# A change to a kernel

A Trainium2 kernel in raw Bass. Each change is traced through the code before it is run; then its result is given, and at the end why.

## The inputs

From the reference program:

~~~python
D_MODEL = 1024
BATCH = 1
SEQ = 1024
DEPTH = 2
DEC_BATCH = 1
DEC_SEQ = 32
PAST_LEN = 2048
CHUNK = 64
EPS = 1e-6
DH = 64
H_A = D_MODEL // (2 * DH)
A_W = H_A * DH
H_I = 8
D_I = 64
K_TOP = 256
QBLK = 64
N_BUCKETS = 32
T5_MAX_DIST = 1024
DK_B = 128
DV_B = 128
H_B = D_MODEL // (2 * DV_B)
B_KW = H_B * DK_B
B_VW = H_B * DV_B
H_C = D_MODEL // DH
C_W = H_C * DH
C_BACK = 8
C_WIN = C_BACK * CHUNK
REL_CLIP = 128
D_FF = ((-(-8 * D_MODEL // 3) + 255) // 256) * 256
N_EVEN = (DEPTH + 1) // 2
N_ODD = DEPTH // 2
EVEN_SIZES = (A_W, A_W, A_W, H_I * D_I, D_I, H_I, B_KW, B_KW, B_VW, B_VW)
EVEN_IN = sum(EVEN_SIZES)
kernel_name = "hybrid_streaming_dsa_hgrn2_chunkband"
F32 = jnp.float32
_drawn_inputs = setup_inputs
def setup_inputs(seed: int = 0) -> dict:
    key = jax.random.key(seed)
    ks = jax.random.split(key, 26)
    def nrm(k, shape, s):
        return jax.random.normal(k, shape, F32) * s
    c_buf = min(C_WIN, PAST_LEN)
    return {
        "x_prompt": nrm(ks[0], (BATCH, SEQ, D_MODEL), 1.0),
        "x_sample": nrm(ks[1], (DEC_BATCH, DEC_SEQ, D_MODEL), 1.0),
        "c_prompt": nrm(ks[2], (BATCH, D_MODEL), 1.0),
        "c_sample": nrm(ks[3], (DEC_BATCH, D_MODEL), 1.0),
        "cache_a_k": nrm(ks[4], (N_EVEN, DEC_BATCH, PAST_LEN, H_A, DH), 1.0),
        "cache_a_v": nrm(ks[5], (N_EVEN, DEC_BATCH, PAST_LEN, H_A, DH), 1.0),
        "cache_a_kidx": nrm(ks[6], (N_EVEN, DEC_BATCH, PAST_LEN, D_I), 1.0),
        "state_b": nrm(ks[7], (N_EVEN, DEC_BATCH, H_B, DK_B, DV_B), 0.5),
        "cache_c_k": nrm(ks[8], (N_ODD, DEC_BATCH, c_buf, H_C, DH), 1.0),
        "cache_c_v": nrm(ks[9], (N_ODD, DEC_BATCH, c_buf, H_C, DH), 1.0),
        "w_ada": nrm(ks[10], (DEPTH, D_MODEL, 6 * D_MODEL), 0.3 * D_MODEL ** -0.5),
        "b_ada": nrm(ks[11], (DEPTH, 6 * D_MODEL), 0.02),
        "norm_mix": 1.0 + nrm(ks[12], (DEPTH, D_MODEL), 0.05),
        "norm_ffn": 1.0 + nrm(ks[13], (DEPTH, D_MODEL), 0.05),
        "norm_final": 1.0 + nrm(ks[14], (D_MODEL,), 0.05),
        "w_in_even": nrm(ks[15], (N_EVEN, D_MODEL, EVEN_IN), D_MODEL ** -0.5),
        "w_out_even": nrm(ks[16], (N_EVEN, A_W + B_VW, D_MODEL), (A_W + B_VW) ** -0.5),
        "t5_table": nrm(ks[17], (N_BUCKETS, H_A), 0.5),
        "lb_logits": nrm(ks[18], (N_EVEN + 1, B_KW), 0.5),
        "norm_b_out": 1.0 + nrm(ks[19], (N_EVEN, B_VW), 0.05),
        "w_in_odd": nrm(ks[20], (N_ODD, D_MODEL, 3 * C_W), D_MODEL ** -0.5),
        "w_out_odd": nrm(ks[21], (N_ODD, C_W, D_MODEL), C_W ** -0.5),
        "rel_table_c": nrm(ks[22], (N_ODD, 2 * REL_CLIP + 1, H_C), 0.5),
        "w_ffn_gate": nrm(ks[23], (DEPTH, D_MODEL, D_FF), D_MODEL ** -0.5),
        "w_ffn_up": nrm(ks[24], (DEPTH, D_MODEL, D_FF), D_MODEL ** -0.5),
        "w_ffn_down": nrm(ks[25], (DEPTH, D_FF, D_MODEL), D_FF ** -0.5),
    }
def setup_inputs(seed=0):
    import zlib
    import numpy as np
    out = dict(_drawn_inputs(seed))
    spreads = {}
    factors = {'cache_a_k': 5.438,
     'cache_a_v': 4.295,
     'cache_a_kidx': 4.522,
     'cache_c_k': 5.286,
     'cache_c_v': 4.239,
     'norm_ffn': 4.753,
     't5_table': 8.0,
     'norm_b_out': 8.0,
     'rel_table_c': 7.034}
    for name, (base, spread) in spreads.items():
        noise = np.random.default_rng([zlib.crc32(name.encode()), seed]).standard_normal(out[name].shape)
        drawn = base * np.exp(spread * noise) if base else spread * noise
        out[name] = __import__('jax').numpy.asarray(drawn.astype(out[name].dtype))
    for name, factor in factors.items():
        out[name] = (out[name] * factor).astype(out[name].dtype)
    return out
~~~

## The kernel

This version passes the check below. Parts that the changes do not touch are left out, as marked.

~~~python
import math
from contextlib import ExitStack
import numpy as np
import concourse.bass as bass
from concourse import mybir
F32 = mybir.dt.float32
I32 = mybir.dt.int32
I16 = mybir.dt.int16
BF16 = mybir.dt.bfloat16
F32R = mybir.dt.float32r
ACT = mybir.ActivationFunctionType
ALU = mybir.AluOpType
AX_X = mybir.AxisListType.X
P = 128
D = 1024
KD = D // P
T = 1024
S = 32
N = T + S
# ... lines 20 to 27 left out
KF = FF // P
# ... lines 29 to 31 left out
THIRD = N // 3
# ... lines 33 to 48 left out
    def sb(self, name, shape, dt=F32):
        return self.stack.enter_context(self.nc.sbuf_tensor(name, shape, dt))
    def ps(self, name, shape, dt=F32):
        return self.stack.enter_context(self.nc.psum_tensor(name, shape, dt))
    def sem(self, name):
        self.sems.append(self.nc.alloc_semaphore(name))
        return self.sems[-1]
# ... lines 56 to 67 left out
        self.hi, self.lo = m.sb(f"{name}_hi", shape, F32R), m.sb(f"{name}_lo", shape, F32R)
    def rest(self, at):
        return self.hi[at].bitcast(F32)
def passes(pe, out, w_hi, w_lo, hi, lo, start, stop, onto=False):
# ... lines 72 to 77 stand in the diff
    return last
ADA_GROUP = 4
# ... lines 80 to 86 left out
PLAIN_PARTS = [p for p in range(len(TRUNK_PARTS)) if p not in SEVENTHS]
PLAIN_FIRST = {p: sum(TRUNK_PARTS[q] for q in PLAIN_PARTS if q < p) for p in PLAIN_PARTS}
# ... lines 89 to 94 stand in the diff
UP_FIRST, DOWN_FIRST = KD // 2, KD // 2 + KF
M1, M2, M3, M4, M5, M6, M7, B12 = range(1, 9)
# ... lines 97 to 106 left out
RING, RING_WIDE = 6, 8
# ... lines 108 to 111 left out
class TrunkPlan:
    def __init__(self, last):
        self.units = [("out", j, 0, KD) for j in range(KD // 2)] + [("up", f, 0, KD) for f in range(KF)]
        for first, nk in zip(PART_FIRST, TRUNK_PARTS):
            self.units += [("down", j, first, nk) for j in range(KD // 2)]
        end = len(self.units)
# ... lines 118 to 124 left out
        self.events, u, order = [], DOWN_FIRST, []
        while u < len(self.units):
# ... lines 127 to 149 left out
            elif u == end - 1:
                for t in range(2):
                    self.events += [("mm", u, t), ("end", u, t)]
                a, b = u + 1, u + 2
                self.events += [("sum", 0, 0), ("inverse", 0, 0), ("mm", u, 2), ("sum", 0, 1), ("spread", 0, 0), ("norm", 0, 0)]
                self.events += [("inverse", 0, 1), ("end", u, 2), ("mm", a, 0), ("spread", 0, 1), ("sum", 0, 2), ("norm", 0, 1)]
                self.events += [("end", a, 0), ("mm", b, 0), ("end", b, 0), ("mm", a, 1), ("spread", 0, 2), ("norm", 0, 2)]
# ... lines 157 to 163 stand in the diff
        self.step = {at: s for s, at in enumerate(steps)}
        self.last_step = {u: s for s, (u, t) in enumerate(steps)}
        self.steps = steps
        self.product_no = {at: n for n, at in enumerate(order)}
        self.bank, self.free_after, self.read_no, self.copy_no = {}, {}, {}, {}
# ... lines 169 to 204 left out
        self.slot_no = {at: i for i, at in enumerate(self.slots)}
        self.last_slot = {u: i for i, (u, _) in enumerate(self.slots)}
        self.place, self.before, held, narrow, wide = [], [], {}, 0, 0
        for i, (u, n) in enumerate(self.slots):
# ... lines 209 to 214 left out
            else:
                to, narrow, wide = narrow % RING, narrow + 1, wide + (u >= end)
            self.place.append(to)
            self.before.append(held.get(to))
            held[to] = i
# ... lines 220 to 226 stand in the diff
QUAD = 4 * KH * HALF
AHEAD = 6
class TrunkPlaces:
    def __init__(self, base, top):
        sums, kept, raw, ring = 2 * 4 * KH * P, 6 * 4 * HALF, 2 * 8 * KD * P, RING * 8 * KH * P
        after = base + 14 * QUAD
# ... lines 233 to 237 left out
        self.end = after + sums + kept + raw + ring
class WeightsAhead:
# ... lines 240 to 243 left out
        self.raw = [nc.alloc_sbuf_tensor_at(f"{name}_raw{b}", [P, 2 * KD * P], F32, offset=places.raw + 8 * KD * P * b) for b in range(2)]
        self.hi = nc.alloc_sbuf_tensor_at(f"{name}_ring_hi", [P, RING, KH * P], F32R, offset=places.ring)
        self.lo = nc.alloc_sbuf_tensor_at(f"{name}_ring_lo", [P, RING, KH * P], F32R, offset=places.ring + 4 * RING * KH * P)
# ... lines 247 to 251 left out
    def loads(self, sp):
        for u in range(2):
            for a in range(2):
                sp.dma_start(self.raw[u][:].rearrange("p (a k n) -> p a k n", a=2, k=KD)[:, a], self.w[2 * u + a]).then_inc(self.w_in[u], 16)
# ... lines 256 to 268 left out
def trunk_phase(nc, io, l, x, c, places, early, mix_stored, next_pair=None, samples_stored=None):
    last = l == 1
    plan = TrunkPlan(last)
    units, events = plan.units, plan.events
# ... lines 273 to 276 left out
    with Tools(nc) as m:
# ... lines 278 to 300 left out
        h_hi_t, h_lo_t = at("h_hi", [P, KD, N], F32R, 0), at("h_lo", [P, KD, N], F32R, 4 * QUAD)
        tmp = [at(f"tmp{b}", [P, THIRD], F32, 8 * QUAD + 4 * THIRD * b) for b in range(3)]
        value = [at(f"value{b}", [P, THIRD], F32, 8 * QUAD + 4 * THIRD * (3 + b)) for b in range(3)]
        wide_hi = at("wide_hi", [P, 2, KH * P], F32R, 9 * QUAD)
        wide_lo = at("wide_lo", [P, 2, KH * P], F32R, 9 * QUAD + 8 * KH * P)
        raw, ring_hi, ring_lo = early.raw, early.hi, early.lo
# ... lines 307 to 322 left out
        pair = [m.ps(f"{name}_acc{b}", [P, 2, 512]) for b in range(4)]
# ... lines 324 to 326 left out
        w_hi, w_ready, combined, mid, step_done = (
            m.sem(f"{name}_{s}") for s in ("w_hi", "w_ready", "combined", "mid", "step"))
        src_in = [[m.sem(f"{name}_src_in{b}{half}") for half in range(2)] for b in range(4)]
        eps_set, src_hi, src_ready = (m.sem(f"{name}_{s}") for s in ("eps", "src_hi", "src_ready"))
        x_in = [m.sem(f"{name}_x_in{j}") for j in range(UP_FIRST)]
# ... lines 332 to 351 left out
            m.sem(f"{name}_{s}") for s in ("added", "squared", "summed", "ssq", "root", "inverse"))
        scaled, h_hi, h_ready = (m.sem(f"{name}_{s}") for s in ("scaled", "h_hi", "h_ready"))
# ... lines 354 to 359 stand in the diff
        def blocks_view(tile):
            return tile[:].rearrange("p (a k n) -> p a k n", a=2, k=KD)
        def wide_view(tile):
            return tile[:].rearrange("p (k n) -> p k n", k=KD)
# ... lines 364 to 373 left out
        def weights_ready(eng, i):
            if i >= AHEAD:
                eng.wait_ge(w_ready, i + 1 - AHEAD)
# ... lines 377 to 391 left out
        def slot_free(eng, i):
# ... lines 393 to 404 left out
            elif u < SEVEN:
                eng.wait_ge(pair_done, pair_no(2 + n // 2, u - UP_FIRST, n % 2))
# ... lines 407 to 409 left out
            else:
                eng.wait_ge(step_done, plan.last_step[u] + 1)
# ... lines 412 to 428 left out
        def part_over(eng, p):
# ... lines 430 to 432 left out
            else:
                eng.wait_ge(step_done, plan.last_step[u] + 1)
# ... lines 435 to 453 left out
        def mixed(eng, p, q, h):
            eng.wait_ge(eighth_mix, 6 * place_no(p) + 2 * [M5, M6, M4].index(q) + h + 1)
# ... lines 456 to 530 left out
        def _(sp):
            def weights(u):
                kind, j, first, nk = units[u]
# ... lines 534 to 539 stand in the diff
                    elif kind == "down":
                        src_w, dst = io["w_down"][l][2 * j + a][:, first:first + nk, :], raw[b][:, raw_half(u, nk)[a]].rearrange("p (k n) -> p k n", k=nk)
                    elif kind == "tok":
                        half = slice(a * KD // 2, (a + 1) * KD // 2)
                        to, of = divmod(TOK_WIDE * j, 512)
# ... lines 545 to 580 left out
        def _(pool):
# ... lines 582 to 663 left out
            for i in range(plan.slot_no[DOWN_FIRST, 0], len(plan.slots)):
                u, n = plan.slots[i]
                kind, j, first, nk = units[u]
# ... lines 667 to 697 left out
        def _(pe):
# ... lines 699 to 719 left out
            def block_sums(b):
                pe.wait_ge(out_summed, add_no(UP_FIRST - 1, b, 1) + 1)
# ... lines 722 to 821 left out
                done.then_inc(product_done, 1)
            def matmuls(u, t):
# ... lines 824 to 839 stand in the diff
                lo, hi = THIRDS[t]
                p = PART_FIRST.index(first) if kind == "down" else None
                of_hi, of_lo = (part_hi[p], part_lo[p]) if kind == "down" else (h_hi_t, h_lo_t)
                for a in range(2):
                    for k in range(nk):
# ... lines 845 to 849 left out
                        if a == 0 and kind == "z" and j == 0:
                            pe.wait_ge(h_ready, KD * t + k + 1)
                        w_hi_v, w_lo_v = (v[:, P * (k % KH):P * (k % KH) + P] for v in slot(u, n))
                        done = passes(pe, pair[s % 3][:, a, 0:THIRD], w_hi_v, w_lo_v, of_hi[:, k, lo:hi], of_lo[:, k, lo:hi],
                                      k == 0, k == nk - 1)
# ... lines 855 to 860 stand in the diff
                    if t == 2:
                        pe.wait_ge(summed, 2)
# ... lines 863 to 889 left out
            for what, u, t in events:
                if what == "mm":
# ... lines 892 to 897 stand in the diff
                    spread_inverses(t)
        @block.scalar
        def _(act):
# ... lines 901 to 923 left out
            def upper(product, k):
                if product in (M1, M2, B12, M3):
                    h, first = plain(product)
                    act.wait_ge(unit_ready, unit_no(h, first + k) + 1)
                    if product == M2 and k == 0:
                        act.wait_ge(out_done, 4 * UP_FIRST)
# ... lines 930 to 947 left out
                act.activation(quad[product][0][:, k], source[product][:, k], ACT.Copy).then_inc(quad_hi, 1)
# ... lines 949 to 958 left out
            def cast_slot(i):
# ... lines 960 to 963 left out
                if u in plan.split_no:
# ... lines 965 to 969 left out
                    act.activation(slot(u, to)[0][:, 0:own.shape[-1]], own, ACT.Copy).then_inc(act_hi, 1)
# ... lines 971 to 975 left out
                act.activation(slot(u, to)[0], factor_of(u, to), ACT.Copy).then_inc(act_hi, 1)
            def keep_m1(f):
# ... lines 978 to 985 left out
                act.activation(values_of(f)[0][:], pair_of(f, 0)[:, :, 0:BLOCK], ACT.Copy).then_inc(m1_kept[b], 1)
            def keep_m5(f):
# ... lines 988 to 991 left out
                act.activation(values_of(f)[2][:], pair_of(f, 3)[:, :, 0:BLOCK], ACT.Copy).then_inc(m5_kept[b], 1)
# ... lines 993 to 1008 left out
            def part_half(p, k):
                if k == 0:
                    place_free(act, p)
                act.wait_ge(part_in[k], 16 * (PLAIN_PARTS.index(p) + 1))
                act.activation(part_hi[p][:, k], part_raw[p][:, k], ACT.Copy).then_inc(part_upper, 1)
            def eighth_half(p, product):
# ... lines 1015 to 1024 left out
                act.activation(eighth_hi[p, product][:], eighth_raw[p, product][:], ACT.Copy).then_inc(eighth_upper, 1)
# ... lines 1026 to 1043 left out
            def squares(u, t):
                kind, j, first, nk = units[u]
# ... lines 1046 to 1055 left out
                    else:
                        act.activation(total[t][:], x[:, 0, lo:hi], ACT.Square).then_inc(squared, 1)
# ... lines 1058 to 1070 stand in the diff
                                  ).then_inc(stored[r], 16)
                    return copies + 1
                lo, hi = THIRDS[t]
                for a in range(2):
# ... lines 1075 to 1077 left out
                    done = act.activation(value[r][:], pair[s % 3][:, a, 0:THIRD], ACT.Copy)
                done.then_inc(copied, 1)
                act.wait_ge(copied, n + 1)
                for a in range(2):
# ... lines 1082 to 1087 stand in the diff
                               ).then_inc(root, 1)
            def upper_halves(t):
# ... lines 1090 to 1098 left out
            for b in range(4):
                for k in range(KD):
                    if b and k % KH == 0:
                        act.wait_ge(src_in[b][k // KH], 16)
                    act.activation(mix_hi[:, k, BLOCK * b:BLOCK * b + BLOCK], mix_tile(b, k), ACT.Copy).then_inc(src_hi, 1)
# ... lines 1104 to 1174 left out
            for what, u, t in events:
                if what == "end":
                    kind = units[u][0]
                    if u in plan.squared:
                        squares(u, t)
                    elif kind in ("z", "tok"):
                        copies = outputs(u, t, copies)
# ... lines 1182 to 1187 stand in the diff
                    upper_halves(t)
            for r in range(min(copies, 3)):
                act.wait_ge(stored[r], 16 * ((copies - r + 2) // 3))
        @block.vector
        def _(dve):
# ... lines 1193 to 1330 left out
            def eighth_rest(p, product, h):
                dve.wait_ge(eighth_upper, 7 * place_no(p) + DOWN_ORDER.index(product) + 1)
# ... lines 1333 to 1342 left out
            def seventh_residual(u, product):
                j, bank = units[u][1], pair[plan.bank[u, product]]
# ... lines 1345 to 1359 left out
            def residual(u, t):
                kind, j, first, nk = units[u]
                s = plan.step[u, t]
                dve.wait_ge(step_done, s + 1)
# ... lines 1364 to 1387 left out
            def lower_half(t, k):
# ... lines 1389 to 1395 left out
                done.then_inc(h_ready, 1)
            def norm(t):
# ... lines 1398 to 1400 left out
                for k in range(KD):
                    if KD * t + k >= 3:
                        dve.wait_ge(h_ready, KD * t + k - 2)
                    for lo, hi, s in THIRD_SPANS[t]:
                        own = slice(lo - THIRD * t, hi - THIRD * t)
                        done = dve.scalar_tensor_tensor(out=tmp[(KD * t + k) % 3][:, own], in0=x[:, k, lo:hi],
                                                        scalar=gain[:, k, s:s + 1], in1=pair[3][:, t % 2, own],
# ... lines 1408 to 1410 left out
                        lower_half(t, k - 1)
# ... lines 1412 to 1417 stand in the diff
            def scale(k, t):
                lo, hi = THIRDS[t]
                dve.wait_ge(spread, t + 1)
                dve.scalar_tensor_tensor(out=x[:, k, lo:hi], in0=x[:, k, lo:hi], scalar=gain[:, k:k + 1],
                                         in1=pair[3][:, t % 2, 0:THIRD], op0=ALU.mult, op1=ALU.mult).then_inc(scaled, 1)
# ... lines 1423 to 1523 left out
SAMPLE_KEYS = PAST + S
SAMPLE_AT = score_offset(TILES)
def choosing(m, score, mask_sample_dram, room):
    rows = [(P, score_offset(i), P * (i + 1)) for i in range(2, TILES)] + [(S, SAMPLE_AT, SAMPLE_KEYS)]
# ... lines 1528 to 1539 left out
        for j, (p, at, width) in enumerate(rows):
# ... lines 1541 to 1546 left out
    def choose(dve):
# ... lines 1548 to 1573 left out
        for j, (p, at, width) in enumerate(rows):
# ... lines 1575 to 1588 left out
        for i in range(2):
            end = score_offset(i + 1)
            dve.memset(score[:, score_offset(i):end], 0.0).then_inc(masked, 1)
            dve.wait_ge(masked, R + 1 + i)
            dve.memset(score[0:CHUNK, end - CHUNK:end], MASKED)
    def store(sp):
        sp.wait_ge(masked, R)
        sp.dma_start(mask_sample_dram, score[0:S, SAMPLE_AT:SAMPLE_AT + SAMPLE_KEYS]).then_inc(stored, 16)
# ... lines 1597 to 1602 left out
class FrontPlan:
    def __init__(self):
        pairs = [tuple(FRONT_CHUNKS[n:n + 2]) for n in range(0, Z0_CHUNKS, 2)]
        units = [("z", p) for p in pairs]
        self.units = units[:7] + [("tok", 2), ("tok", 3)] + units[7:] + [("tok", 0), ("tok", 1)]
        self.steps = [(u, "z", a, t) for t in range(3) for u in range(2) for a in range(2)]
        for u, (kind, what) in enumerate(self.units):
# ... lines 1610 to 1616 stand in the diff
        self.first_step = {u: s for s, (u, _, _, _) in reversed(list(enumerate(self.steps)))}
        self.index = []
# ... lines 1619 to 1622 left out
        for lo in range(0, PAST, 1024):
# ... lines 1624 to 1636 left out
    def chunk(self, s):
        u, kind, a, t = self.steps[s]
        return self.units[u][1][a] if kind == "z" else None
def front_phase(nc, io, moving, low_at, score, c, next_pair):
    plan = FrontPlan()
    units, steps = plan.units, plan.steps
    with Tools(nc) as m:
        raw_at = nc.sbuf_base
        raw = [m.sb(f"f_raw{b}", [P, 2 * KD * P]) for b in range(2)]
        w = [Halves(m, f"f_w{b}", [P, 2 * KD * P]) for b in range(2)]
        stage = [m.sb(f"f_stage{b}", [P, THIRD]) for b in range(3)]
# ... lines 1648 to 1650 left out
        relu = [m.sb(f"f_relu{b}", [P, 2, 512]) for b in range(2)]
# ... lines 1652 to 1656 left out
        pick = m.sb("f_pick", [P, 2 * ADA_GROUP])
        eps = m.sb("f_eps", [P, 1])
        acc = [m.ps(f"f_acc{b}", [P, 512]) for b in range(3)]
# ... lines 1660 to 1662 left out
        w_ready, step_done, copied, w_piece = (m.sem(f"f_{x}") for x in ("w_ready", "step", "copied", "w_piece"))
# ... lines 1664 to 1666 left out
        dots_ready, relu_ready, scored = m.sem("f_dots"), m.sem("f_relu"), m.sem("f_scored")
        silu_zero, silu_set, pick_zero, pick_set = (m.sem(f"f_{x}") for x in ("silu_zero", "silu_set", "pick_zero", "pick"))
        ada_in = [m.sem(f"f_ada_in{b}") for b in range(6)]
        ada_half, ada_copied, ada_turned, ada_added = (
            m.sem(f"f_ada_{x}") for x in ("half", "copied", "turned", "added"))
# ... lines 1672 to 1683 stand in the diff
        block = m.block()
        flat = q[:].rearrange("p a n -> p (a n)")
# ... lines 1686 to 1702 left out
        def wide_view(tile):
            return tile[:].rearrange("p (k n) -> p k n", k=KD)
        @block.sync
        def _(sp):
            def weights(u):
                kind, what = units[u]
# ... lines 1709 to 1714 stand in the diff
                        sp.dma_start(wide_view(raw[b])[:, half, :], io["wt0"][at][:, half, of:of + TOK_WIDE]
                                     ).then_inc(w_in[b], 16)
                    return
                for a, chunk in enumerate(what):
# ... lines 1719 to 1755 left out
            for u in range(2, len(units)):
                weights(u)
                if u == 2:
                    sp.wait_ge(h_ready, 3 * KD)
# ... lines 1760 to 1774 left out
            sp.wait_ge(lines_out, 48)
            sp.wait_ge(w_ready, len(units))
# ... lines 1777 to 1782 stand in the diff
        @block.gpsimd
        def _(pool):
            pool.memset(c.ones[:], 1.0).then_inc(ones_set, 1)
            pool.memset(c.ident[:], 0.0).then_inc(ident_zero, 1)
# ... lines 1787 to 1796 left out
            pool.wait_ge(pick_zero, 1)
            for j in range(4):
# ... lines 1799 to 1809 stand in the diff
                for lo in range(0, n, KD * P // 2):
                    own = slice(lo, lo + KD * P // 2)
                    pool.tensor_copy(w[b].hi[:, own], raw[b][:, own]).then_inc(w_piece, 1)
# ... lines 1813 to 1817 left out
        def _(pe):
            def index_unit(n):
                i, rows, pair, src, lo, wide, at = plan.index[n]
# ... lines 1821 to 1873 left out
            def t5_line_of(n):
                lo, hi = pieces[n]
                if n == 0:
                    pe.wait_ge(tables_in, 48)
                elif n == 4:
# ... lines 1879 to 1884 stand in the diff
            square_sums(1)
            t5_line_of(2)
# ... lines 1887 to 1895 left out
            for s, (u, kind, a, t) in enumerate(steps):
# ... lines 1897 to 1903 left out
                if kind == "tok":
                    lo, hi = TOK_TILES[t]
                    w_hi_v, w_lo_v = wide_view(w[b].hi), wide_view(w[b].lo)
# ... lines 1907 to 1913 stand in the diff
                        done = passes(pe, acc[s % 3][0:hi - lo, 0:TOK_WIDE], moving.hi[:, k, lo:hi], moving.lo[:, k, lo:hi],
                                      w_hi_v[:, k, :], w_lo_v[:, k, :], k == 0, k == KD - 1)
                    else:
                        done = passes(pe, acc[s % 3][:, 0:THIRD], w_hi_v[:, k, :], w_lo_v[:, k, :],
                                      moving.hi[:, k, lo:hi], moving.lo[:, k, lo:hi], k == 0, k == KD - 1)
                    if k == KD - 1:
# ... lines 1920 to 1925 stand in the diff
                    for i in range(TILES + 1):
                        lo, hi = TOK_TILES[i]
                        done = pe.transpose(ada_acc[0:hi - lo, HA * i:HA * i + HA], ki[DH:DH + HA, lo:hi],
                                            c.ident[DH:DH + HA, DH:DH + HA])
# ... lines 1930 to 1933 left out
        def _(act):
            def relus(n):
                i, rows, pair, src, lo, wide, at = plan.index[n]
                act.wait_ge(dots_ready, n + 1)
                if n >= 2:
                    act.wait_ge(scored, 2 * n - 2)
                act.activation(relu[n % 2][0:rows, :, 0:wide], dots[n % 2][0:rows, :, 0:wide], ACT.Relu,
                               scale=DH ** -0.5).then_inc(relu_ready, 1)
            def ada_item(what, g):
                if what == "half1":
# ... lines 1944 to 1946 left out
                    act.activation(ada_rows[:], rows_bank(g), ACT.Copy).then_inc(ada_copied, 1)
# ... lines 1948 to 1955 left out
            def evacuate(s):
                u, kind, a, t = steps[s]
                act.wait_ge(step_done, s + 1)
                chunk = plan.chunk(s)
                if s in store_no:
                    n = store_no[s]
                    if n >= 3:
# ... lines 1963 to 1969 stand in the diff
                                  ).then_inc(stored[n % 3], 16)
                    return
                lo, hi = THIRDS[t]
                if chunk == KI:
                    act.activation(ki[:, lo:hi], acc[s % 3][:, 0:THIRD], ACT.Copy).then_inc(copied, 1)
# ... lines 1975 to 1978 left out
                elif chunk in range(QI, QI + 4):
                    first = max(lo, FRONT_TOKENS)
                    act.activation(q[:, chunk - QI, first - FRONT_TOKENS:hi - FRONT_TOKENS],
                                   acc[s % 3][:, first - lo:THIRD], ACT.Copy).then_inc(copied, 1)
                else:
                    act.activation(stage[n % 3][:], acc[s % 3][:, 0:THIRD], ACT.Copy).then_inc(copied, 1)
                    act.wait_ge(copied, s + 1)
                    act.dma_start(io["z0"][chunk][:, lo:hi], stage[n % 3][:]).then_inc(stored[n % 3], 16)
            def even_squares(t):
                lo, hi = THIRDS[t]
                act.wait_ge(x_in[t], 32)
                for k in range(0, KD, 2):
# ... lines 1991 to 1993 left out
                    act.activation(stage[n % 3][:], x_of(k)[:, lo:hi], ACT.Square).then_inc(squares[0], 1)
            def roots(t):
                lo, hi = THIRDS[t]
                act.wait_ge(summed, KD * t + KD)
                act.activation(rstd[:, lo:hi], acc[t][:, 0:THIRD], ACT.Sqrt, bias=eps[:, 0:1], scale=1.0 / D).then_inc(root, 1)
            def upper_halves(t):
                lo, hi = THIRDS[t]
                for k in range(KD):
                    act.wait_ge(modulated, KD * t + k + 1)
                    act.activation(moving.hi[:, k, lo:hi], x_of(k)[:, lo:hi], ACT.Copy).then_inc(h_hi, 1)
# ... lines 2004 to 2021 left out
            act.activation(rel_line[:, 0:far], rel[:, 0:1].to_broadcast([HC, far]), ACT.Copy, scale=DH ** 0.5).then_inc(rel_scaled, 1)
            act.activation(rel_line[:, far:BAND_LEN], rel, ACT.Copy, scale=DH ** 0.5).then_inc(rel_scaled, 1)
# ... lines 2024 to 2052 left out
        def _(dve):
            dve.memset(eps[:], EPS).then_inc(eps_set, 1)
            def odd_squares(t):
                lo, hi = THIRDS[t]
                dve.wait_ge(x_in[t], 32)
                for k in range(1, KD, 2):
# ... lines 2059 to 2061 left out
                    dve.tensor_tensor(stage[n % 3][:], x_of(k)[:, lo:hi], x_of(k)[:, lo:hi], ALU.mult).then_inc(squares[1], 1)
# ... lines 2063 to 2088 left out
            def lower_half(t, k):
                lo, hi = THIRDS[t]
                dve.wait_ge(h_hi, KD * t + k + 1)
                dve.tensor_tensor(moving.lo[:, k, lo:hi], x_of(k)[:, lo:hi], moving.rest((slice(None), k, slice(lo, hi))),
                                  ALU.subtract).then_inc(h_ready, 1)
# ... lines 2094 to 2109 left out
            for n, (i, rows, pair, src, lo, wide, at) in enumerate(plan.index):
                dve.wait_ge(relu_ready, n + 1)
                out = score[0:rows, at:at + wide]
                for hd in range(2):
                    by = w_index[0:rows, i, 2 * pair + hd:2 * pair + hd + 1]
                    if pair == hd == 0:
                        dve.tensor_scalar(out, relu[n % 2][0:rows, hd, 0:wide], by, None, ALU.mult).then_inc(scored, 1)
                    else:
                        dve.wait_ge(scored, 2 * n + hd if hd else 2 * first[at] + 2)
                        dve.scalar_tensor_tensor(out=out, in0=relu[n % 2][0:rows, hd, 0:wide], scalar=by, in1=out,
                                                 op0=ALU.mult, op1=ALU.add).then_inc(scored, 1)
                first[at] = n
            dve.wait_ge(scored, 2 * len(plan.index))
            for i in range(2, TILES):
                end = score_offset(i + 1)
                dve.memset(score[0:CHUNK, end - CHUNK:end], OUT_OF_REACH).then_inc(fenced, 1)
# ... lines 2126 to 2134 left out
        self.after = after
# ... lines 2136 to 2139 left out
        self.at, self.end = at, at + 8 * width + 8 * T
# ... lines 2141 to 2152 left out
def attention_phase(nc, name, io, z, q0, k0, vt, v0, skew, width, heads, back, mask, side, ident, mix, first, s_stored, last_stored,
# ... lines 2154 to 2156 left out
    units = [(g, i) for g in range(pairs) for i in range(TILES)]
# ... lines 2158 to 2161 left out
    steps = []
# ... lines 2163 to 2208 left out
    with Tools(nc) as m:
# ... lines 2210 to 2212 left out
        def sb(tile, shape):
            for n, (at, end) in enumerate(sorted(places)):
                if nc.sbuf_base <= at < nc.sbuf_base + 4 * math.prod(shape[1:]):
                    m.sb(f"{name}_kept_free{n}", [P, (end - nc.sbuf_base) // 4])
            return m.sb(tile, shape)
# ... lines 2218 to 2232 left out
        turn = [m.ps(f"{name}_turn{b}", [P, 512]) for b in range(2)]
# ... lines 2234 to 2275 left out
        def _(sp):
# ... lines 2277 to 2300 left out
            def side_small_loads():
# ... lines 2302 to 2307 left out
                if side.mask_dram is not None:
                    for j in range(4):
                        sp.dma_start(s_mask[S * j:S * j + S, :], side.mask_dram).then_inc(s_mask_in, 16)
# ... lines 2311 to 2405 left out
        def _(pe):
# ... lines 2407 to 2436 left out
            def values(s):
# ... lines 2438 to 2445 left out
                at, bank = P * (u % 4), out[u // 4 % 2]
# ... lines 2447 to 2483 left out
            def side_turns(s, j):
# ... lines 2485 to 2488 left out
                for c in range(lo, hi):
                    rows = P if c < side.blocks else S
# ... lines 2491 to 2531 left out
        def _(dve):
# ... lines 2533 to 2592 left out
            def side_top(s):
                g = group(s)
                parts = len(side.pieces) + side.tail
# ... lines 2596 to 2742 left out
        at, self.io, self.c = nc.sbuf_base, io, c
# ... lines 2744 to 2819 left out
        for side, first, own, landed in ((self.f, FB, self.f_in, None), (self.q, QB, self.q_in, self.f_in[1])):
# ... lines 2821 to 2836 left out
def recurrence(nc, io, c, head, mix, next_weights, samples_stored, tiles_stored, tail_stored):
# ... lines 2838 to 2840 left out
    with Tools(nc) as m:
# ... lines 2842 to 2855 left out
        kT_ps, dS, out, turn = (m.ps(f"hg_{x}_ps", [P, 512]) for x in ("kT", "dS", "out", "turn"))
# ... lines 2857 to 2883 left out
        def slot_no(n, slot, pr):
# ... lines 2885 to 2892 left out
        def bank(name, p):
# ... lines 2894 to 2966 left out
        def _(dve):
            dve.memset(eps[:], EPS).then_inc(eps_set, 1)
            def rise(n, lv, pr):
                dve.wait_ge(pairs_done, slot_no(n, lv + 1, pr))
                own_side = sides(part(r, n, pr), lv, 1)
                dve.tensor_tensor(own_side, own_side, block_totals(n, lv, pr, 0), ALU.mult).then_inc(r_ready, 1)
            def choose_pairs(n, slot, pr):
                dve.wait_ge(pairs_done, slot_no(n, slot, pr))
# ... lines 2975 to 2977 left out
                bank = ring[slot % 2][pr]
# ... lines 2979 to 3011 left out
                dve.tensor_tensor(gate[:, :, lo:hi], bank("turn", p)[:].rearrange("p (h n) -> p h n", h=HB)[:, :, 0:hi - lo],
                                  gate[:, :, lo:hi], ALU.mult).then_inc(finished, 1)
# ... lines 3014 to 3057 left out
        def _(act):
# ... lines 3059 to 3066 left out
            def clear():
# ... lines 3068 to 3070 left out
                for rows in (slice(32, 64), slice(64, P)):
                    fill(v[rows, TILES, :].rearrange("p (a n) -> p a n", a=HB), 0.0).then_inc(v_pad, 1)
# ... lines 3073 to 3093 left out
            def gate_scale(hd):
                act.wait_ge(gate_silu, 1)
                act.activation(gate[:, hd, :], gate[:, hd, :], ACT.Copy, scale=head.gnorm[:, hd:hd + 1]).then_inc(gate_done, 1)
            act.wait_ge(att_zero, 2)
            def place(n):
                if n >= 2:
                    act.wait_ge(out_done, 3 * (n - 1))
                for pr in range(2):
                    heads = slice(6 * pr, 6 * pr + 6)
                    act.wait_ge(pairs_done, slot_no(n, SMALL + 1, pr))
# ... lines 3104 to 3108 left out
                for pr in range(2):
                    heads = slice(6 * pr, 6 * pr + 6)
                    act.wait_ge(pairs_done, slot_no(n, SMALL + 2, pr))
# ... lines 3112 to 3121 left out
            def turned_keys(p):
# ... lines 3123 to 3125 left out
                act.activation(kT[p % 2][:], bank("kT", p)[:], ACT.Copy).then_inc(kT_copied, 1)
# ... lines 3127 to 3178 left out
        def _(pe):
            def pairs(n, slot, pr):
                step = max(slot - 1, 0)
                pe.wait_ge(k_ready, step_no(n, step, pr))
# ... lines 3183 to 3187 left out
                else:
                    pe.wait_ge(r_ready, step_no(n, step, pr))
# ... lines 3190 to 3195 left out
                bank = ring[slot % 2][pr]
                for hl in range(2):
                    hd = 2 * pr + hl
                    for j in range(3):
                        at, tile = 3 * hl + j, ROUND * n + P * j
                        if slot <= SMALL:
                            for b in range(4):
                                tok = slice(tile + 32 * b, tile + 32 * b + 32)
# ... lines 3204 to 3206 left out
                        elif slot == SMALL + 1:
                            for b in (0, 2):
                                tok = tile + 32 * b
# ... lines 3210 to 3298 left out
class Constants:
    def __init__(self, m):
        self.mod = m.sb("mod", [P, 2, 6, KD, 2])
        self.gains = m.sb("gains", [P, 4, KD, 2])
        self.norms = m.sb("norms", [P, 5, KD])
        self.silu_c = m.sb("silu_c", [P, KD, 2])
# ... lines 3305 to 3310 stand in the diff
    dram("skew_a", [HA, P * SKEW_A])
    dram("skew_s", [HA, S * SKEW_S])
    dram("skew_c", [HC, P * SKEW_C])
    dram("mask_s", [S, SAMPLE_KEYS])
# ... lines 3315 to 3411 left out
def kernel(**inputs):
# ... lines 3413 to 3424 left out
    def rows(z):
# ... lines 3426 to 3438 left out
~~~

## The check

Each version is built for the chip and then run in the instruction-level simulator with its race detector on. The run must end, and the outputs must be finite and agree with the reference within bounds. A version can fail by a data race, a semaphore race, a deadlock, NaN or inf, wrong values, a read of memory that it has not written, or a refusal by the build. The simulator fills memory that was never written with NaN and refuses most reads of bytes that still belong to an earlier tile.

## Change 1, to the kernel above

~~~diff
--- before.py
+++ after.py
@@ -72,6 +72,12 @@
     pe.matmul(out, w_hi, hi, start=start, stop=False, skip_group_check=onto)
     pe.matmul(out, w_hi, lo, start=False, stop=False, skip_group_check=onto)
     return pe.matmul(out, w_lo, hi, start=False, stop=stop, skip_group_check=onto)
+def sample_parts(pe, out, samples, w):
+    for turn in range(2):
+        for g in range(4):
+            k = 2 * g + turn
+            last = pe.matmul(out[S * g:S * g + S, 0:TOK_WIDE], samples[:, k, :], w[:, k, :], start=turn == 0, stop=turn == 1)
+    return last
 def product(pe, out, blocks):
     for k, sides in enumerate(blocks):
         last = passes(pe, out, *sides, start=k == 0, stop=k == len(blocks) - 1)
@@ -89,6 +95,8 @@
 THIRD_SPANS = [SPANS[0:1], SPANS[1:2], SPANS[2:4]]
 TOK_WIDE = 256
 TOK_TILES = [(lo, min(lo + P, N)) for lo in range(0, N, P)]
+TOK_SAMPLES = len(TOK_TILES) - 1
+TOK_ORDER = [TOK_SAMPLES] + list(range(TOK_SAMPLES))
 BLOCK, HALF, KH = N // 4, N // 2, KD // 2
 BLOCK_SPANS = [[(BLOCK * b, BLOCK * b + BLOCK, 0)] for b in range(3)] + [[(3 * BLOCK, T, 0), (T, N, 1)]]
 HALF_SPANS = [[(0, HALF, 0)], [(HALF, T, 0), (T, N, 1)]]
@@ -157,7 +165,10 @@
                 self.events += [("end", a, 1), ("mm", b, 1), ("end", b, 1), ("mm", a, 2), ("end", a, 2), ("mm", b, 2), ("end", b, 2)]
                 u += 3
             else:
-                for t in range(len(TOK_TILES) if self.units[u][0] == "tok" else 3):
+                if self.units[u][0] == "tok":
+                    self.events += [("mm", u, TOK_SAMPLES), ("parts", u, TOK_SAMPLES), ("mm", u, 0), ("fold", u, TOK_SAMPLES),
+                                    ("end", u, TOK_SAMPLES), ("end", u, 0)]
+                for t in range(1, TOK_SAMPLES) if self.units[u][0] == "tok" else range(3):
                     self.events += [("mm", u, t), ("end", u, t)]
                 u += 1
         steps = [(u, t) for e, u, t in self.events if e == "mm"]
@@ -220,7 +231,7 @@
         self.by_act = [SEVEN <= u < DOWN_FIRST or u in self.split_no for i, (u, n) in enumerate(self.slots)]
         self.act_no = [sum(self.by_act[:i]) for i in range(len(self.slots))]
         self.mids, n = {}, 0
-        for u in list(range(UP_FIRST)) + [u for u, t in steps if t == (len(TOK_TILES) if self.units[u][0] == "tok" else 3) - 1]:
+        for u in list(range(UP_FIRST)) + [u for u, t in steps if t == (TOK_ORDER[-1] if self.units[u][0] == "tok" else 2)]:
             for i in range(1 if self.units[u][0] == "down" else 3):
                 n += 1
                 self.mids[self.slot_no[u, i]] = n
@@ -354,6 +365,8 @@
         pool_summed, spread = m.sem(f"{name}_pool_summed"), m.sem(f"{name}_spread")
         copied, stored = m.sem(f"{name}_copied"), [m.sem(f"{name}_stored{b}") for b in range(3)]
         y_stored = m.sem(f"{name}_y_stored")
+        parts_copied, folded, samples_ready = m.sem(f"{name}_parts_copied"), m.sem(f"{name}_folded"), m.sem(f"{name}_samples")
+        samples = tmp[1][:, 0:KD * S].rearrange("p (k n) -> p k n", n=S)
         ahead = next_pair(m, base + 11 * QUAD) if next_pair else None
         assert ahead is None or ahead.end <= base + 14 * QUAD
         block = m.block()
@@ -534,6 +547,8 @@
                 b = u % 2
                 if u >= 2:
                     weights_ready(sp, plan.last_slot[u - 4 if DOWN_FIRST + 2 <= u < plan.z_first else u - 2])
+                    if units[u - 2][0] == "tok":
+                        sp.wait_ge(step_done, plan.step[u - 2, TOK_SAMPLES] + 1)
                 for a in range(2):
                     if kind == "up":
                         src_w, dst = io["w_up" if a else "w_gate"][l][j], blocks_view(raw[b])[:, a]
@@ -824,16 +839,21 @@
                 kind, j, first, nk = units[u]
                 s = plan.step[u, t]
                 bank_free(u, t)
+                if kind == "tok" and t == TOK_SAMPLES:
+                    for n in range(KD // 2):
+                        weights_ready(pe, plan.slot_no[u, n])
+                    if j == 0:
+                        pe.wait_ge(samples_ready, 1)
+                    sample_parts(pe, pair[s % 3][:, 0], samples, wide_view(raw[u % 2])).then_inc(step_done, 1)
+                    return
                 if kind == "tok":
                     lo, hi = TOK_TILES[t]
                     for k in range(KD):
                         n = k // 2
-                        if t == 0 and k % 2 == 0:
-                            weights_ready(pe, plan.slot_no[u, n])
                         w_hi_v, w_lo_v = (v[:, TOK_WIDE * (k % 2):TOK_WIDE * (k % 2) + TOK_WIDE] for v in slot(u, n))
                         done = passes(pe, pair[s % 3][0:hi - lo, 0, 0:TOK_WIDE], h_hi_t[:, k, lo:hi], h_lo_t[:, k, lo:hi],
                                       w_hi_v, w_lo_v, k == 0, k == KD - 1)
-                        if t == len(TOK_TILES) - 1 and k in (1, 3, 5):
+                        if t == TOK_ORDER[-1] and k in (1, 3, 5):
                             done.then_inc(mid, 1)
                     done.then_inc(step_done, 1)
                     return
@@ -855,6 +875,10 @@
                         if t == 2 and (k == nk - 1 or k % KH == KH - 1) and not (a and k == nk - 1):
                             done.then_inc(mid, 1)
                 done.then_inc(step_done, 1)
+            def fold(u):
+                bank = pair[plan.step[u, TOK_SAMPLES] % 3]
+                pe.wait_ge(parts_copied, units[u][1] + 1)
+                pe.matmul(bank[0:S, 1, 0:TOK_WIDE], c.fold[:], tmp[0][:, 0:TOK_WIDE], start=True, stop=True).then_inc(folded, 1)
             def sums(t):
                 pe.wait_ge(added, plan.spare_free)
                 if last:
@@ -892,6 +916,8 @@
                     matmuls(u, t)
                 elif what == "product":
                     seventh(u, t)
+                elif what == "fold":
+                    fold(u)
                 elif what == "sum":
                     sums(t)
                 elif what == "spread":
@@ -1058,13 +1084,17 @@
             def outputs(u, t, copies):
                 kind, j, first, nk = units[u]
                 s, n = plan.step[u, t], plan.copy_no[u, t] - 1
-                act.wait_ge(step_done, s + 1)
+                side = int(kind == "tok" and t == TOK_SAMPLES)
+                if side:
+                    act.wait_ge(folded, j + 1)
+                else:
+                    act.wait_ge(step_done, s + 1)
                 if kind == "tok":
                     lo, hi = TOK_TILES[t]
                     r = copies % 3
                     if copies >= 3:
                         act.wait_ge(stored[r], 16 * (copies // 3))
-                    act.activation(value[r][0:hi - lo, 0:TOK_WIDE], pair[s % 3][0:hi - lo, 0, 0:TOK_WIDE], ACT.Copy
+                    act.activation(value[r][0:hi - lo, 0:TOK_WIDE], pair[s % 3][0:hi - lo, side, 0:TOK_WIDE], ACT.Copy
                                    ).then_inc(copied, 1)
                     act.wait_ge(copied, n + 1)
                     act.dma_start(io["zt1"][lo:hi, TOK_WIDE * j:TOK_WIDE * (j + 1)], value[r][0:hi - lo, 0:TOK_WIDE]
@@ -1082,6 +1112,14 @@
                     r = (copies + a) % 3
                     act.dma_start(io["z1"][2 * j + a][:, lo:hi], value[r][:]).then_inc(stored[r], 16)
                 return copies + 2
+            def copy_parts(u):
+                s, j = plan.step[u, TOK_SAMPLES], units[u][1]
+                act.wait_ge(step_done, s + 1)
+                if j == 0:
+                    act.wait_ge(h_ready, 3 * KD)
+                else:
+                    act.wait_ge(folded, j)
+                act.activation(tmp[0][:, 0:TOK_WIDE], pair[s % 3][:, 0, 0:TOK_WIDE], ACT.Copy).then_inc(parts_copied, 1)
             def roots(t):
                 act.wait_ge(ssq_ready, t + 1)
                 act.activation(token_root[:, t, :], pair[3][:, t % 2, THIRD:THIRD + 3], ACT.Sqrt, bias=eps[:, 0:1], scale=1.0 / D
@@ -1182,6 +1220,8 @@
                     uppers_after(u, t)
                 elif what == "read":
                     uppers_after(u, t)
+                elif what == "parts":
+                    copy_parts(u)
                 elif what == "sum":
                     roots(t)
                 elif what == "norm":
@@ -1412,6 +1452,10 @@
                     if t == 1 and k == KH:
                         token_inverses(2)
                 lower_half(t, KD - 1)
+                if t == 2:
+                    dve.wait_ge(h_ready, 3 * KD)
+                    dve.tensor_tensor(samples, h_hi_t[:, :, T:N].bitcast(F32), h_lo_t[:, :, T:N].bitcast(F32), ALU.add
+                                      ).then_inc(samples_ready, 1)
             def token_inverses(t):
                 dve.wait_ge(root, t + 1)
                 dve.reciprocal(token_root[:, t, :], token_root[:, t, :]).then_inc(inverse, 1)
@@ -1610,7 +1654,7 @@
             if u < 2:
                 continue
             if kind == "tok":
-                self.steps += [(u, kind, what, t) for t in range(len(TOK_TILES))]
+                self.steps += [(u, kind, what, t) for t in TOK_ORDER]
             else:
                 self.steps += [(u, kind, a, t) for a in range(len(what)) for t in range(3)]
         self.last_step = {u: s for s, (u, _, _, _) in enumerate(self.steps)}
@@ -1672,12 +1716,16 @@
         lines_out, fenced = m.sem("f_lines_out"), m.sem("f_fenced")
         c_in, b_in, norms_in, tables_in = (m.sem(f"f_{x}_in") for x in ("c", "b", "norms", "tables"))
         x_in = [m.sem(f"f_x_in{t}") for t in range(3)]
+        fold_set = m.sem("f_fold")
+        fold_no = {s: n for n, s in enumerate(s for s, (u, kind, a, t) in enumerate(steps) if kind == "tok" and t == TOK_SAMPLES)}
         ident_zero, ident_set, ones_set, eps_set, silu_ready = (
             m.sem(f"f_{x}") for x in ("ident_zero", "ident", "ones", "eps", "silu"))
         t5_ready, t5_scaled, rel_scaled, lines_stored = (m.sem(f"f_{x}") for x in ("t5", "t5_scaled", "rel_scaled", "lines"))
         squares = [m.sem(f"f_squares{a}") for a in range(2)]
         summed, root, inverse, unit_ready, gain_step = (m.sem(f"f_{x}") for x in ("summed", "root", "inverse", "unit", "gain"))
         modulated, h_hi, h_ready = (m.sem(f"f_{x}") for x in ("modulated", "h_hi", "h_ready"))
+        parts_copied, folded, samples_ready = m.sem("f_parts_copied"), m.sem("f_folded"), m.sem("f_samples")
+        samples = relu[1][:, 0, 0:KD * S].rearrange("p (k n) -> p k n", n=S)
         choose, store_mask = choosing(m, score, io["mask_s"], q)
         ahead = next_pair(m, raw_at)
         assert ahead.end <= raw_at + 2 * 8 * KD * P
@@ -1709,6 +1757,8 @@
                 b = u % 2
                 if u >= 2:
                     sp.wait_ge(w_ready, u - 1)
+                    if units[u - 2][0] == "tok":
+                        sp.wait_ge(step_done, plan.first_step[u - 2] + 1)
                 if kind == "tok":
                     at, of = divmod(TOK_WIDE * what, 512)
                     for half in (slice(0, KD // 2), slice(KD // 2, KD)):
@@ -1777,6 +1827,7 @@
             projected = store_no[plan.last_step[len(units) - 3]] + 1
             for r in range(3):
                 sp.wait_ge(stored[r], 16 * len(range(r, projected, 3)))
+            sp.wait_ge(step_done, plan.first_step[len(units) - 1] + 1)
             ahead.loads(sp)
             store_mask(sp)
             ahead.done(sp)
@@ -1799,11 +1850,17 @@
                 rows = slice(32 * j, 32 * j + 32)
                 pool.tensor_copy(pick[rows, 2 * j:2 * j + 2], c.ident[rows, 32 * j:32 * j + 2]).then_inc(pick_set, 1)
                 pool.wait_ge(pick_set, j + 1)
+                pool.tensor_copy(c.fold[rows, :], c.ident[rows, 32 * j:32 * j + 32]).then_inc(fold_set, 1)
             ins, pieces_cast = [0, 0], 0
             for u, (kind, what) in enumerate(units):
                 b = u % 2
                 ins[b] += 2 if kind == "tok" else len(what) + (KI in what)
                 n = 2 * KD * P if kind == "tok" else len(what) * KD * P
+                if u == units.index(("tok", 2)):
+                    pool.wait_ge(scored, 2 * len(plan.index))
+                    pool.wait_ge(h_ready, 3 * KD)
+                    pool.tensor_tensor(samples, moving.hi[:, :, T:N].bitcast(F32), moving.lo[:, :, T:N].bitcast(F32), ALU.add
+                                       ).then_inc(samples_ready, 1)
                 pool.wait_ge(w_in[b], 16 * ins[b])
                 if u >= 2:
                     pool.wait_ge(step_done, plan.last_step[u - 2] + 1)
@@ -1879,6 +1936,12 @@
                     pe.wait_ge(t5_scaled, 2)
                 pe.matmul(dots[n // 2 % 2][0:HA, n % 2, 0:hi - lo], t5, onehot[:, lo:hi], start=True, stop=True
                           ).then_inc(t5_ready, 1)
+            def fold(s):
+                if fold_no[s] == 0:
+                    pe.wait_ge(fold_set, 4)
+                pe.wait_ge(parts_copied, fold_no[s] + 1)
+                pe.matmul(acc[s % 3][0:S, TOK_WIDE:2 * TOK_WIDE], c.fold[:], relu[0][:, 0, 0:TOK_WIDE], start=True, stop=True
+                          ).then_inc(folded, 1)
             square_sums(0)
             t5_line_of(0)
             t5_line_of(1)
@@ -1907,7 +1970,11 @@
                 else:
                     lo, hi = THIRDS[t]
                     w_hi_v, w_lo_v = blocks_view(w[b].hi)[:, a], blocks_view(w[b].lo)[:, a]
-                for k in range(KD):
+                if s in fold_no:
+                    if fold_no[s] == 0:
+                        pe.wait_ge(samples_ready, 1)
+                    sample_parts(pe, acc[s % 3], samples, wide_view(raw[b])).then_inc(step_done, 1)
+                for k in range(KD) if s not in fold_no else ():
                     if s in (0, 4, 8):
                         pe.wait_ge(h_ready, KD * t + k + 1)
                     if kind == "tok":
@@ -1920,6 +1987,8 @@
                         done.then_inc(step_done, 1)
                     for n in plan.beside.get((s, k), ()):
                         index_unit(n)
+                if s - 1 in fold_no:
+                    fold(s - 1)
                 if s == 11:
                     pe.wait_ge(copied, 9)
                     pe.wait_ge(ada_added, ADA_FIRST)
@@ -1963,7 +2032,16 @@
                         act.wait_ge(stored[n % 3], 16 * (n // 3))
                 if kind == "tok":
                     lo, hi = TOK_TILES[t]
-                    act.activation(stage[n % 3][0:hi - lo, 0:TOK_WIDE], acc[s % 3][0:hi - lo, 0:TOK_WIDE], ACT.Copy
+                    at = 0
+                    if s in fold_no:
+                        at = TOK_WIDE
+                        if fold_no[s] == 0:
+                            act.wait_ge(scored, 2 * len(plan.index))
+                        else:
+                            act.wait_ge(folded, fold_no[s])
+                        act.activation(relu[0][:, 0, 0:TOK_WIDE], acc[s % 3][:, 0:TOK_WIDE], ACT.Copy).then_inc(parts_copied, 1)
+                        act.wait_ge(folded, fold_no[s] + 1)
+                    act.activation(stage[n % 3][0:hi - lo, 0:TOK_WIDE], acc[s % 3][0:hi - lo, at:at + TOK_WIDE], ACT.Copy
                                    ).then_inc(copied, 1)
                     act.wait_ge(copied, s + 1)
                     act.dma_start(io["zt0"][lo:hi, TOK_WIDE * a:TOK_WIDE * (a + 1)], stage[n % 3][0:hi - lo, 0:TOK_WIDE]
@@ -3305,6 +3383,7 @@
         self.b_ada = m.sb("b_ada", [P, 2 * 6 * KD])
         self.ident = m.sb("ident", [P, P])
         self.ones = m.sb("ones", [P, P])
+        self.fold = m.sb("fold", [P, S])
 def build_program(nc, io):
     def dram(name, shape):
         io[name] = nc.dram_tensor(f"scratch_{name}", shape, F32, kind="Internal").ap()
~~~

### Trace

1. The hunks, in order.
- `sample_parts`: 8 plain matmuls, 4 groups `g` on PSUM partitions `32g:32g+32`, columns 0:256, `k = 2g + turn`, `start` on turn 0.
- `TOK_SAMPLES = 8`, `TOK_ORDER = [8, 0..7]`.
- `TrunkPlan.events`: for tok units mm 8, parts, mm 0, fold, end 8, end 0, then tiles 1..7.
- `mids`: keyed on t = 7.
- Trunk semaphores `parts_copied`, `folded`, `samples_ready`; `samples` = `tmp[1][:, 0:256]`.
- Trunk SP: a wait on `step_done` before `raw[b]` is reloaded after a tok unit.
- Trunk PE: `sample_parts` into `pair[s % 3][:, 0]` from `raw[u % 2]`; the weight waits move there; `fold` writes side 1 from `tmp[0]`.
- Trunk ACT: `outputs` reads side 1 after `folded`; `copy_parts` writes `tmp[0]`.
- Trunk DVE: `norm(2)` writes `samples`.
- Front: steps in `TOK_ORDER`; `fold_set`, `fold_no`; `samples` in `relu[1]`; two SP waits; Pool fills `c.fold` and `samples`; PE `fold(s)` into `acc[s % 3]` columns 256:512 from `relu[0]`; ACT copies the parts.
- `Constants.fold` [128, 32].

2. Values and legality. N = 1056, so tile 8 is tokens 1024:1056, 32 rows. `samples[:, k, :]` is [128, 32] F32 and `wide_view(raw)[:, k, :]` is [128, 256] F32, so both operands share a dtype. The groups cover k = (0,1), (2,3), (4,5), (6,7). The Trainium skill, "PSUM — Partial Sum Buffer", says a first matmul clears bits only in the quadrants it writes, and groups in different quadrants of one bank are independent. Each group writes one quadrant, so the four starts do not disturb one another. Output starts 0, 32, 64 and 96 are the column-tile positions.
`c.fold[32j:32j+32, :] = ident[rows, 32j:32j+32]` is four stacked identities, so `fold` sums the four parts. In the front, its `start=True` clears bits on quadrant 0 of a bank whose parts are already copied (`parts_copied`), and nothing accumulates there later. Sizes: 256 ≤ THIRD = 352 and 256 ≤ 512. `c.fold` adds 128 bytes per partition.

3. `c.fold` writers. The Pool copy follows `pool.wait_ge(pick_set, j + 1)`. The `pick` copy reads the same `ident` rows, and each core reads its own partitions. PE waits `fold_set >= 4` before the first fold. The trunk runs in a later block, and the boundary lines are left out.

4. Front unit order. `units[:7]`, then tok 2 at u = 7, tok 3 at u = 8, more z units, then tok 0 and tok 1 last. `fold_no` runs 0..3. Is there a cycle through Pool? At u = 7 Pool waits `scored >= 2*len(index)` before casting `w[1]` for unit 7. That is met only if all index units sit beside steps before u = 7, and `plan.beside` is left out. If any index unit sat beside (s, k) of a fold step, the empty k loop would drop it. The printed lines do not show such a placement. `scored` at its full count means DVE has read the last `relu`, so Pool's write into `relu[1]` and ACT's write into `relu[0]` (same wait) are ordered after it.

5. Front hand-off for a sample step s.
- PE: `sample_parts` raises `step_done` to s+1.
- PE then runs step s+1 in `acc[(s+1) % 3]` and raises it to s+2, then `fold(s)` waits `parts_copied >= fold_no+1`.
- ACT `evacuate(s)`: waits `step_done >= s+1`, copies columns 0:256, waits `folded >= fold_no+1`, and copies columns 256:512.
- Does step s+1 need `copied >= s+1`? With three banks its wait concerns step s−2, which ACT finishes earlier. The line is left out, and the printed `pe.wait_ge(copied, 9)` is at s = 11, before any tok step. No cycle appears.
- The bank is touched in the order PE, ACT, PE, ACT, each behind a wait.
- `relu[0]` is rewritten for fold n only after `folded >= n`.
- `copied` still rises once per step, so `act.wait_ge(copied, s + 1)` holds.

6. Front `raw[b]` now has PE as a reader. Load to read: PE's wait on `w_ready` for the unit is in left-out lines. Pool raises it after `pool.wait_ge(w_in[b], 16 * ins[b])`, so the DMA is covered by that chain. Read to reload: `sp.wait_ge(step_done, plan.first_step[u - 2] + 1)`, and the first step of a tok unit is the sample step, incremented on its last matmul. The Trainium skill, "TensorE: Matmul & The Clock Gate", states that matmuls complete in program order, so that one increment covers all eight. `ahead` overlays `raw_at`; the new wait on `first_step[len(units) - 1] + 1` covers both last units. It cannot block PE, which needs nothing from `ahead.loads`.

7. Trunk `samples` in `tmp[1]`. `norm` rotates `tmp[(8t + k) % 3]`; for t = 2 the indices are 16..23, so `tmp[1]` is used at 16, 19, 22 and `tmp[0]` at 18, 21. DVE waits `h_ready >= 24` before writing `samples`, which follows every `lower_half`, and each of those follows ACT's upper half. ACT waits the same value before writing `tmp[0]` for j = 0. Overlap with `value`? `tmp` occupies 8·QUAD + 0..4224 bytes and `value` starts at 8·QUAD + 4224. They are disjoint. In the last layer `samples_ready` is never waited for unless tok units exist, and they write `zt1` only for the next layer.

8. Trunk banks. Step s writes `pair[s % 3]` side 0. `copy_parts` waits `step_done >= s+1`. Step s+1 uses another pair. `fold` writes side 1, a separate bank, after `parts_copied >= j+1`. Is side 1 free? Its earlier reader is ACT's `outputs` of step s−3 or before, which `bank_free(u, t)` covers at step s. When step s+3 reuses the pair, it waits on the copy number of end 8, and that copy follows `folded`, hence also `copy_parts`. The end events come in order 8, 0, 1, …, the same as the steps, so `copy_no` follows the order of the steps. `free_after` itself is left out. ACT's order is parts, end 8, end 0; PE's order is mm 8, mm 0, fold. mm 0 needs the copy of s−2, which precedes parts on ACT, so no cycle forms.

9. Trunk removed waits. The `weights_ready` waits at t == 0 are gone, but all four are now taken at t = 8, which PE runs first. They also cover the load of `raw[u % 2]` through the casts. Reload is held by `step_done >= plan.step[u-2, 8] + 1`, and u−2 has the same parity. `mid` now fires at t = 7, the last step, and `mids` is keyed on the same value. `last_step` is that step too. The casts needed at step s depend on slots freed by earlier units only, so the earlier wait adds no cycle.

10. Weighing. No printed line shows an unordered access, a miscounted semaphore or a wrong index. The riskiest new access is PE's direct read of `raw` against the next load, closed by the `step_done` waits on SP in steps 6 and 9. Open points lie in unprinted lines: the placement of `plan.beside` against Pool's `scored` wait (a deadlock), and other users of `relu` or `tmp`. The version is expected to pass.

Verdict before the run: it passes the check (chance of passing: 70 in 100).

### Result

The version failed with a data race.

~~~text
RaceCondition: Serialization hazard (Pool instruction with Q7 core 0 reading SBUF partitions 96-111 then Pool instruction with Q7 core 6 reading SBUF partitions 96-111): the earlier instruction is Pool instruction #19 and engine Pool is only synchronized with Pool instructions through #18 when the current instruction issues; two Q7 cores both reading, or both writing, the same 16 SBUF partitions at the same time can corrupt data and hang the Pool engine (seen on trn2 hardware). Make the Pool engine wait for the earlier instruction's completion before it issues the current one.
Earlier instruction:
I-269 :  PL TensorCopy wait:S[f_pick]>=4 out=[dt.float32@fold_set+3072:[[32, 32], [1, 32]]] in=[dt.float32@ident_set+12384:[[128, 32], [1, 32]]]  update:S[f_fold]++1
Current instruction:
I-271 :  PL TensorCopy wait:S[f_w_in0]>=48 out=[dt.float32r@f_w0_hi_set:[[2048, 128], [1, 512]]] in=[dt.float32@f_raw0_set:[[2048, 128], [1, 512]]]  update:S[f_w_piece]++1
~~~

## Trying a fix

The message sets Pool instruction #19, I-269, with core 0 reading partitions 96-111, against I-271, with core 6 reading them. I-269 is the change's `c.fold` copy at `j = 3`, where `rows` is 96:128. Cores are counted from the operand's start partition, so cores 0 and 1 serve those rows. I-271 is the first `w[b].hi` cast from partition 0, where 96-111 belong to core 6 (96 / 16). Its `w_in` wait orders the DMA only. `pick_set >= 4` reaches #18, the `pick` copy, not the `c.fold` copy behind it. Folds 1 and 2 have the same exposure on rows 32:96. Pool must wait for all four `fold_set` increments before the casts. One wait after the loop suffices, because successive iterations use disjoint rows and the `pick` wait orders each iteration's pair.

~~~diff
--- before.py
+++ after.py
@@ -1852,4 +1852,5 @@
                 pool.wait_ge(pick_set, j + 1)
                 pool.tensor_copy(c.fold[rows, :], c.ident[rows, 32 * j:32 * j + 32]).then_inc(fold_set, 1)
+            pool.wait_ge(fold_set, 4)
             ins, pieces_cast = [0, 0], 0
             for u, (kind, what) in enumerate(units):
~~~

Each fold copy raises `fold_set` by 1, so the count of 4 is reached only when all four are complete, before the first cast issues. The producers are earlier Pool instructions that need nothing later, so the wait adds no cycle and no space. PE's wait for 4 stays valid. The remaining risk is a later fault hidden by this early stop, likely around the direct reads of `raw`, the banks or `plan.beside`. Chance of passing: 77 in 100.

The patched version passed the check.

The pass confirms that Pool's wait on `fold_set` closes the reported hazard, and that no second fault lay behind it in this check; the patched version was not run on a chip. The patch cures the fault and keeps the whole change, giving up only the overlap of the last `c.fold` copy with the first cast. "Folds 1 and 2 have the same exposure" is false: Pool was already synchronized "through #18", and both come before it.

## Why change 1 failed

The rule comes from the message: two Q7 cores must not both read, or both write, the same 16 SBUF partitions at once, even where the tensors differ. Before the change `pool.wait_ge(pick_set, j + 1)` followed every `pick` copy, the last copy of each trip. The Trainium skill, "GPSIMD Engine Reference", says that consecutive Pool instructions do not synchronise the cores. The message reports possible corruption and hangs, seen on trn2 hardware.

The trace in hindsight. Step 3 went wrong. It relied on "each core reads its own partitions" and checked only the instruction before the new copy and PE's `fold_set >= 4`. No step looked at the Pool instruction after it, where the same partitions fall to another core. The diff showed the sign: the neighbouring `pick` copy is followed at once by a wait on Pool itself, while the `c.fold` copy had none.

Step 10 repeated the mistake: its claim that no printed line shows an unordered access was false, and its expected pass was wrong. Its open points, `plan.beside` and other users of `relu` or `tmp`, did not fail the patched version, which differs by one wait.

To carry over. When a change adds a GPSIMD compute instruction in raw Bass, check it against the Pool instructions before and after it that neither a wait on Pool covering the earlier one's completion nor an explicit drain separates from it. Count the Q7 cores from each operand's start partition. If two of these instructions both read, or both write, the same 16 SBUF partitions with different cores, Pool needs before the later one a wait for the completion of the earlier one, or of a Pool compute instruction between them, or an explicit drain, even when the tensors differ. The same is needed where one reads data that a different core wrote in the other.
